# A change to a kernel

A Trainium2 kernel in Tile for eight cores. Each change is traced through the code before it is run; then its result is given, and at the end why.

## The inputs

From the reference program:

~~~python
D_MODEL = 2048
BATCH = 1
SEQ = 512
DEPTH = 1
MIX_WIDTH = D_MODEL
FOURIER_HEAD_DIM = 128
FOURIER_HEADS = (MIX_WIDTH // 2) // FOURIER_HEAD_DIM
FOURIER_WIDTH = FOURIER_HEADS * FOURIER_HEAD_DIM
GMLP_HEAD_DIM = 128
GMLP_HEADS = (MIX_WIDTH - FOURIER_WIDTH) // GMLP_HEAD_DIM
GMLP_WIDTH = GMLP_HEADS * GMLP_HEAD_DIM
CHUNK = 128
IN_WIDTH = FOURIER_WIDTH + 2 * GMLP_WIDTH
D_FF = (-(-8 * D_MODEL // (3 * 256))) * 256
EPS = 1e-6
kernel_name = "hybrid_fnet_gmlp_encoder_block"
_drawn_inputs = setup_float32
def setup_float32(seed: int = 0) -> dict:
    key = jax.random.key(0)
    ks = jax.random.split(key, 16)
    f32 = jnp.float32
    L = DEPTH
    x = jax.random.normal(ks[0], (BATCH, SEQ, D_MODEL), f32)
    norm_mix = 1.0 + 0.02 * jax.random.normal(ks[1], (L, D_MODEL), f32)
    w_in = jax.random.normal(ks[2], (L, D_MODEL, IN_WIDTH), f32) * D_MODEL ** -0.5
    w_fourier = jax.random.normal(ks[3], (L, FOURIER_HEADS, FOURIER_HEAD_DIM, FOURIER_HEAD_DIM), f32) * FOURIER_HEAD_DIM ** -0.5
    sgu_norm = 1.0 + 0.02 * jax.random.normal(ks[4], (L, GMLP_WIDTH), f32)
    w_spatial = jax.random.normal(ks[5], (L, GMLP_HEADS, CHUNK, CHUNK), f32) * CHUNK ** -0.5
    b_spatial = 1.0 + 0.02 * jax.random.normal(ks[6], (L, GMLP_HEADS, CHUNK), f32)
    w_out = jax.random.normal(ks[7], (L, MIX_WIDTH, D_MODEL), f32) * MIX_WIDTH ** -0.5
    norm_ffn = 1.0 + 0.02 * jax.random.normal(ks[8], (L, D_MODEL), f32)
    w_gate = jax.random.normal(ks[9], (L, D_MODEL, D_FF), f32) * D_MODEL ** -0.5
    w_up = jax.random.normal(ks[10], (L, D_MODEL, D_FF), f32) * D_MODEL ** -0.5
    w_down = jax.random.normal(ks[11], (L, D_FF, D_MODEL), f32) * D_FF ** -0.5
    norm_final = 1.0 + 0.02 * jax.random.normal(ks[12], (D_MODEL,), f32)
    return {"x": x, "norm_mix": norm_mix, "w_in": w_in, "w_fourier": w_fourier,
            "sgu_norm": sgu_norm, "w_spatial": w_spatial, "b_spatial": b_spatial,
            "w_out": w_out, "norm_ffn": norm_ffn, "w_gate": w_gate, "w_up": w_up,
            "w_down": w_down, "norm_final": norm_final}
def setup_float32(seed=0):
    import zlib
    import numpy as np
    out = dict(_drawn_inputs(seed))
    spreads = {}
    factors = {'norm_mix': 3.354,
     'sgu_norm': 24.09,
     'b_spatial': 22.946,
     'norm_ffn': 13.978,
     'norm_final': 8.474}
    for name, (base, spread) in spreads.items():
        noise = np.random.default_rng([zlib.crc32(name.encode()), seed]).standard_normal(out[name].shape)
        drawn = base * np.exp(spread * noise) if base else spread * noise
        out[name] = __import__('jax').numpy.asarray(drawn.astype(out[name].dtype))
    for name, factor in factors.items():
        out[name] = (out[name] * factor).astype(out[name].dtype)
    return out
def setup_inputs():
    return {k: jnp.asarray(v).astype(jnp.bfloat16) for k, v in setup_float32(0).items()}
~~~

## The kernel

This version passes the check below.

~~~python
import numpy as np
import ml_dtypes
import concourse.bass as bass
from concourse import mybir
from concourse.replica_groups import get_hbm_peer
BF = mybir.dt.bfloat16
F32 = mybir.dt.float32
I32 = mybir.dt.int32
AF = mybir.ActivationFunctionType
ALU = mybir.AluOpType
ET = mybir.EngineType
ALL = ("core_a", "core_b", "hbm")
COLS = ("hbm", "core_a", "core_b")
GROUPS = [list(range(8))]
D = 2048
EPS = 1e-6
HS = 257
def input_shard_spec():
    return {
        "x": (None, None, "hbm"),
        "w_in": (None, "hbm", None),
        "norm_mix": (None, "hbm"),
        "w_fourier": (None, ALL, None, None),
        "sgu_norm": (None, ALL),
        "w_spatial": (None, ALL, None, None),
        "b_spatial": (None, ALL, None),
        "w_out": (None, None, COLS),
        "w_gate": (None, None, ALL),
        "w_up": (None, None, ALL),
        "w_down": (None, None, COLS),
        "norm_ffn": (None, COLS),
        "norm_final": (COLS,),
    }
def kernel(tc, ins, outs):
    nc = tc.nc
    out = outs[0]
    x = ins["x"]
    w_in = ins["w_in"]
    kk = [np.concatenate([[256], np.arange(0, 256, 4)]), np.arange(2, 256, 4), np.concatenate([np.arange(1, 256, 4), np.arange(3, 256, 4)])]
    sign = np.where(kk[2] % 4 == 1, -1.0, 1.0)[None, :]
    co, si = ([f(2.0 * np.pi * ((np.arange(128)[:, None] * k[None, :]) % 512) / 512.0) for k in kk] for f in (np.cos, np.sin))
    cs_np = np.concatenate([co[0], si[0], co[1], si[1], co[2], sign * si[2], si[2], -sign * co[2]], axis=1)
    d = np.arange(128)
    ang = 2.0 * np.pi * ((d[:, None] * d[None, :]) % 128) / 128.0
    dft_np = np.concatenate([np.cos(ang), np.sin(ang), cs_np], axis=1).astype(ml_dtypes.bfloat16)
    dft_d = nc.inline_tensor(dft_np, name="dft")
    NDFT = dft_np.shape[1]
    with (
        tc.tile_pool(name="const", bufs=1) as cp,
        tc.tile_pool(name="ps", bufs=1, space=bass.MemoryType.PSUM) as pp,
    ):
        dft = cp.tile([128, NDFT], BF, name="dft")
        ch = dft[:, 0:256]
        ident_t = cp.tile([128, 128], BF, name="ident_t")
        ident = ident_t[:]
        ident2 = cp.tile([128, 64], BF, name="ident2")
        gains = cp.tile([8, 128], BF, name="gains")
        gffn = cp.tile([2, 128], BF, name="gffn")
        gF = cp.tile([128, 2], F32, name="gF")
        gT = cp.tile([128, 8], F32, name="gT")
        wf = cp.tile([128, 128], BF, name="wf")
        wsp = cp.tile([128, 128], BF, name="wsp")
        wspT = cp.tile([128, 128], BF, name="wspT")
        chwf = cp.tile([128, 384], BF, name="chwf")
        b_bc = cp.tile([128, 128], BF, name="b_bc")
        g_sgu_b = cp.tile([128, 1], BF, name="g_sgu_b")
        g_sgu = cp.tile([128, 1], F32, name="g_sgu")
        gfin = cp.tile([128, 256], BF, name="gfin")
        ones = cp.tile([128, 128], BF, name="ones")
        warm = cp.tile([128, 512], BF, name="warm")
        wj = cp.tile([128, 4], F32, name="wj")
        nhalf = cp.tile([128, 4], F32, name="nhalf")
        epst = cp.tile([128, 1], F32, name="epst")
        wgu = cp.tile([128, 16, 1408], BF, name="wgu")
        wd = cp.tile([128, 5, 8, 256], BF, name="wd")
        wdh = cp.tile([128, 4, 256], BF, name="wdh")
        x2a = [cp.tile([128, 8, 512], BF, name=f"x2a{c}") for c in range(2)]
        x2own = [cp.tile([128, 512], BF, name=f"x2own{c}") for c in range(2)]
        ssx_all = cp.tile([128, 8, 4], F32, name="ssx_all")
        ss2_all = cp.tile([128, 8, 4], F32, name="ss2_all")
        sq2 = [cp.tile([128, 512], BF, name=f"sq2{c}") for c in range(2)]
        ss2own = cp.tile([128, 4], F32, name="ss2own")
        ssv_all = cp.tile([128, 8, 4], F32, name="ssv_all")
        ssv = cp.tile([128, 4], F32, name="ssv")
        rstd_bc = cp.tile([128, 512], F32, name="rstd_bc")
        rstd2_bc = cp.tile([128, 512], F32, name="rstd2_bc")
        def bank(i, shape=(128, 512), dtype=F32, name=None):
            return pp.tile(list(shape), dtype, tag=f"b{i}", name=name or f"bank{i}")
        def split_hl(hl, dgi, src, lo):
            nc.vector.tensor_copy(hl[0:64, 0, :], src[0:64])
            nc.vector.tensor_copy(hl[0:64, 1, :], src[64:128])
            nc.vector.tensor_copy(lo[:], src)
            nc.vector.tensor_tensor(out=hl[64:128, 0, :], in0=src[0:64], in1=lo[0:64], op=ALU.subtract)
            nc.vector.tensor_tensor(out=hl[64:128, 1, :], in0=src[64:128], in1=lo[64:128], op=ALU.subtract)
            nc.vector.tensor_tensor(out=dgi[:], in0=ident2[:].unsqueeze(1).unsqueeze(1).to_broadcast([128, 4, 2, 64]),
                                    in1=hl[:].rearrange("p s t -> p t s").unsqueeze(3).to_broadcast([128, 4, 2, 64]), op=ALU.mult)
        def diag_bc(dst, ps, dgi, evac):
            nc.tensor.matmul(ps[:], lhsT=ones[:], rhs=dgi[:].rearrange("p t s q -> p (t s q)"), start=True, stop=True)
            evac(dst, ps[:])
        def rsqrt_mean(dst, src, n, tmp, cols):
            nc.vector.tensor_scalar(out=tmp, in0=src, scalar1=1.0 / n, scalar2=EPS, op0=ALU.mult, op1=ALU.add)
            nc.gpsimd.tensor_tensor(out=dst, in0=tmp, in1=nhalf[:, 0:cols], op=ALU.pow)
        with tc.manual_schedule():
            nc.vector.memset(ones[:], 1.0)
            nc.vector.memset(nhalf[:], -0.5)
            nc.vector.memset(epst[:], EPS)
            nc.gpsimd.affine_select(out=ident, in_=ones[:], pattern=[[-1, 128]], compare_op=ALU.is_equal, fill=0.0, base=0, channel_multiplier=1)
            with tc.tile_pool(name="p1", bufs=1) as p1:
              mixf = p1.tile([128, 8, 512], BF, name="mixf")
              mixg = p1.tile([128, 8, 512], BF, name="mixg")
              other = {z: p1.tile([128, 512], BF, name=f"other_{z}") for z in "vua"}
              with tc.collective(
                    replica_groups=GROUPS,
                    shared_outs=[ssx_all[:], ssv_all[:], mixf[:], mixg[:], x2a[0][:], x2a[1][:]] + [o[:] for o in other.values()],
                    sems=14,
                    stream="a",
              ) as cc:
                wo = p1.tile([128, 16, 256], BF, name="wo")
                yf = p1.tile([128, 513], BF, name="yf")
                yg = p1.tile([128, 512], BF, name="yg")
                xs = p1.tile([128, 4, 1024], BF, name="xs")
                xo = p1.tile([128, 4, 256], BF, name="xo")
                xT = p1.tile([128, 8, 512], BF, name="xT")
                wz = {z: p1.tile([128, 8, 256], BF, name=f"w_{z}") for z in "vua"}
                part = {z: p1.tile([128, 2, 512], BF, name=f"part_{z}") for z in "vua"}
                rad = p1.tile([128, 4, 128], BF, name="rad")
                gev = p1.tile([128, 2, 128], BF, name="gev")
                sqj = [p1.tile([128, 256], BF, name=f"sqj{t}") for t in range(4)]
                ssx = p1.tile([128, 4], F32, name="ssx")
                sst = p1.tile([128, 4], F32, name="sst")
                rstd = p1.tile([128, 4], F32, name="rstd")
                hl = p1.tile([128, 2, 4], BF, name="hl")
                rlo = p1.tile([128, 4], BF, name="rlo")
                a_sb = p1.tile([128, 4, 128], BF, name="a_sb")
                v_pre = p1.tile([128, 4, 128], F32, name="v_pre")
                v_sb = p1.tile([128, 4, 128], BF, name="v_sb")
                vn = p1.tile([128, 4, 128], BF, name="vn")
                uv_c = p1.tile([128, HS], BF, name="uv_c")
                uv_s = p1.tile([128, HS], BF, name="uv_s")
                dg = p1.tile([128, 4, 2, 64], BF, name="dg")
                ut = [p1.tile([128, 256], F32, name=f"ut{b}") for b in range(2)]
                uT = p1.tile([128, 512], BF, name="uT")
                tmpv = p1.tile([128, 4], F32, name="tmpv")
                rstdv = p1.tile([128, 4], F32, name="rstdv")
                svb = p1.tile([128, 512], BF, name="svb")
                x2g = [p1.tile([128, 512], BF, name=f"x2g{c}") for c in range(2)]
                grp_a = nc.scalar.partition_id() // 2
                nc.scalar.dma_start(out=wz["a"][:, 0:4, :], in_=w_in[0].rearrange("(k p) n -> p k n", p=128)[:, 0:4, bass.ds(grp_a * 256, 256)])
                nc.scalar.activation(wj[:], nhalf[:], AF.Gelu_apprx_tanh)
                nc.scalar.dma_start(out=gffn[:], in_=ins["norm_ffn"][0, :].rearrange("(k p) -> k p", p=128))
                nc.vector.memset(warm[:], 0.0)
                wps = bank(2, name="wps")
                for i in range(5):
                    nc.tensor.matmul(wps[:], lhsT=warm[:, 0:128], rhs=warm[:], start=True, stop=True)
                wiv = w_in[0].rearrange("(k p) n -> p k n", p=128)
                xv = x[0].rearrange("(t p) d -> p t d", p=128)
                wov = ins["w_out"][0].rearrange("(k p) n -> p k n", p=128)
                wgv = ins["w_gate"][0].rearrange("(h g c p) n -> p c g h n", p=128, c=2, h=2)
                wuv = ins["w_up"][0].rearrange("(h g c p) n -> p c g h n", p=128, c=2, h=2)
                wgu_v = wgu[:].rearrange("p (c g h) n -> p c g h n", c=2, h=2)
                def load(out_, in_, gate=None):
                    dma = nc.sync.dma_start(out=out_, in_=in_)
                    if gate is not None:
                        tc.add_manual_dep(dma.ins, gate.ins.name, mybir.DependencyInfo(mybir.DependencyClass.Sync, mybir.DependencyReason.DATA), reason="load order")
                def load_gu(c, h, cols, src, lo, hi, gate=None):
                    load(wgu_v[:, c, :, h, cols:cols + hi - lo], src[:, c, :, h, lo:hi], gate)
                def load_first(c, h, gate=None):
                    load_gu(c, h, 640, wgv, 0, 64, gate)
                    load_gu(c, h, 0, wgv, 64, 448)
                    load_gu(c, h, 704, wuv, 0, 320)
                def load_rest(c, gate=None):
                    for h in range(2):
                        load_gu(c, h, 384, wgv, 448, 704, gate)
                        load_gu(c, h, 1024, wuv, 320, 704)
                def load_x(j):
                    nc.sync.dma_start(out=xs[:, :, j * 256:(j + 1) * 256], in_=xv[:, :, j * 256:(j + 1) * 256])
                load_x(0)
                nc.sync.dma_start(out=gains[:], in_=ins["norm_mix"][0, :].rearrange("(k p) -> k p", p=128))
                load_x(1)
                load_x(2)
                grp = nc.sync.partition_id() // 2
                pid_v = nc.vector.partition_id()
                half_v = pid_v % 2
                grp_v = pid_v // 2
                def load_w(z, k0, n, gate=None):
                    load(wz[z][:, k0:k0 + n, :], wiv[:, k0:k0 + n, bass.ds(grp * 256 + {"a": 0, "u": 1024, "v": 2048}[z], 256)], gate)
                load_x(3)
                load_w("a", 4, 4)
                load_w("v", 0, 4)
                load_w("v", 4, 4)
                def send_pair(key, dst, src):
                    sem = cc.sems[key]
                    for arm in tc.SwitchCoreId([ET.Pool], n=128):
                        peer = get_hbm_peer(arm.pa)
                        cc.remote_dma(dst, src(1 - arm.logical % 2), remote_sem=sem, pid=peer.peer_pid,
                                      routing_id=peer.peer_routing_id, dma_engine_mask=peer.peer_dma_mask)
                    cc.wait_inc(sem, 16, acquire=[dst])
                def gather(dst, src, sem):
                    inc = cc.remote_dma_broadcast_einops(dst, src, remote_sem=cc.sems[sem], repeat="R p f -> S p R f")
                    cc.wait_inc(cc.sems[sem], inc, acquire=[dst])
                gps = bank(3, (128, 8), BF, name="gps")
                a_ps = [bank(i, (128, 2, 256), name="a_ps") for i in (0, 1)]
                v_ps = [bank(i, (128, 2, 256), name="v_ps") for i in (2, 3)]
                def transposes(k):
                    tp = bank(4 + k % 4, (128, 512), BF, name="tp")
                    for t in range(4):
                        nc.tensor.transpose(tp[:, t * 128:(t + 1) * 128], xs[:, t, k * 128:(k + 1) * 128], ident)
                    if k == 0:
                        nc.tensor.transpose(gps[:], gains[:], ident_t[0:8, 0:8])
                        nc.vector.tensor_copy(gT[:], gps[:])
                    if k % 2 == 0:
                        nc.scalar.activation(xT[:, k, :], tp[:], AF.Copy, scale=gT[:, k:k + 1])
                    else:
                        nc.vector.tensor_scalar(out=xT[:, k, :], in0=tp[:], scalar1=gT[:, k:k + 1], scalar2=None, op0=ALU.mult)
                def mm_tok(z, ps, k):
                    for t in range(4):
                        nc.tensor.matmul(ps[t // 2][:, t % 2, :], lhsT=xT[:, k, t * 128:(t + 1) * 128], rhs=wz[z][:, k, :], start=(k == 0 and t % 2 == 0), stop=(k == 7), skip_group_check=True)
                def mm_u(b, k):
                    for e in range(2):
                        nc.tensor.matmul(u_ps[b][:, e, :], lhsT=wz["u"][:, k, e * 128:(e + 1) * 128], rhs=xT[:, k, b * 256:(b + 1) * 256], start=(k == 0 and e == 0), stop=(k == 7), skip_group_check=True)
                def evac_tok(key, z, ps):
                    pv = part[z][:].rearrange("p e (t d) -> p e t d", t=4)
                    for t in (0, 2, 1, 3):
                        src = ps[t // 2][:, t % 2, :].rearrange("p (e d) -> p e d", e=2)
                        if t < 2:
                            nc.scalar.activation(pv[:, :, t, :], src, AF.Copy, scale=rstd[:, t:t + 1])
                        else:
                            last = nc.vector.tensor_scalar(out=pv[:, :, t, :], in0=src, scalar1=rstd[:, t:t + 1], scalar2=None, op0=ALU.mult)
                    send_pair(key, other[z][:], lambda e: part[z][:, e, :])
                    return last
                def own(dst, z, lo=0, hi=512):
                    nc.vector.tensor_tensor(out=dst, in0=part[z][:, bass.ds(half_v, 1), lo:hi].rearrange("p e n -> p (e n)"), in1=other[z][:, lo:hi], op=ALU.add)
                for step in ("t0", "t1", "t2", "a0", "t3", "a1", "t4", "t5", "a2", "a3", "t6", "t7", "a4", "a5", "a6", "a7"):
                    k = int(step[1])
                    if step == "t5":
                        for t in range(4):
                            if t % 2:
                                gate = nc.scalar.activation(sqj[t][:], xs[:, t, bass.ds(grp_a * 256, 256)], AF.Square, accum_out=ssx[:, t:t + 1])
                            else:
                                own_x = xs[:, t, bass.ds(grp_v * 256, 256)]
                                nc.vector.scalar_tensor_tensor(out=sqj[t][:], in0=own_x, scalar=1.0, in1=own_x, op0=ALU.mult, op1=ALU.mult, accum_out=ssx[:, t:t + 1])
                        gather(ssx_all[:], ssx[:], 4)
                        load(dft[:], dft_d[:, :])
                        load(wf[:], ins["w_fourier"][0, 0], gate)
                        nc.sync.dma_start(out=wsp[:], in_=ins["w_spatial"][0, 0])
                        load_w("u", 0, 4)
                        load_w("u", 4, 4)
                        load(wo[:, 0:4, :], wov[:, 0:4, :])
                    if step[0] == "t":
                        transposes(k)
                    else:
                        mm_tok("a", a_ps, k)
                nc.vector.tensor_tensor(out=ident2[:], in0=ident[:, 0:64], in1=ident[:, 64:128], op=ALU.add)
                nc.vector.tensor_copy(xo[:], xs[:, :, bass.ds(grp_v * 256, 256)])
                nc.vector.tensor_reduce(out=sst[:], in_=ssx_all[:].rearrange("p r t -> p t r"), axis=mybir.AxisListType.X, op=ALU.add)
                rsqrt_mean(rstd[:], sst[:], D, sst[:], 4)
                gate = evac_tok(0, "a", a_ps)
                load(wo[:, 4:8, :], wov[:, 4:8, :], gate)
                load(wo[:, 8:16, :], wov[:, 8:16, :])
                nc.sync.dma_start(out=b_bc[:], in_=ins["b_spatial"][0, 0:1, :].to_broadcast([128, 128]))
                nc.sync.dma_start(out=g_sgu_b[:], in_=ins["sgu_norm"][0, :].rearrange("(p o) -> p o", o=1))
                load_gu(0, 0, 640, wgv, 0, 64)
                split_hl(hl, dg, rstd[:], rlo)
                for k in range(8):
                    mm_tok("v", v_ps, k)
                own(a_sb[:].rearrange("p t d -> p (t d)"), "a")
                nc.vector.tensor_tensor(out=rad[:, 0:2, :], in0=a_sb[:, 0:2, :], in1=a_sb[:, 2:4, :], op=ALU.add)
                nc.vector.tensor_tensor(out=rad[:, 2:4, :], in0=a_sb[:, 0:2, :], in1=a_sb[:, 2:4, :], op=ALU.subtract)
                nc.vector.tensor_tensor(out=gev[:, 0, :], in0=rad[:, 0, :], in1=rad[:, 1, :], op=ALU.add)
                nc.vector.tensor_tensor(out=gev[:, 1, :], in0=rad[:, 0, :], in1=rad[:, 1, :], op=ALU.subtract)
                evac_tok(1, "v", v_ps)
                cw = bank(7, (128, 256), name="cw")
                nc.tensor.matmul(cw[:, 0:128], lhsT=ch[:, 0:128], rhs=wf[:], start=True, stop=True)
                nc.tensor.matmul(cw[:, 128:256], lhsT=ch[:, 128:256], rhs=wf[:], start=True, stop=True)
                nc.scalar.activation(chwf[:, 0:256], cw[:], AF.Copy, scale=1.0 / 256.0)
                psc = bank(4, (128, HS), name="psc")
                pss = bank(5, (128, HS), name="pss")
                def dft_mm(ps, i):
                    def mm(c0, n, lhsT, col, start, stop):
                        nc.tensor.matmul(ps[:, c0:c0 + n], lhsT=lhsT, rhs=dft[:, 256 + col:256 + col + n], start=start, stop=stop, skip_group_check=True)
                    mm(0, 65, gev[:, 0, :], 65 * i, True, False)
                    mm(65, 64, gev[:, 1, :], 130 + 64 * i, False, False)
                    mm(129, 128, rad[:, 2, :], 258 + 256 * i, False, False)
                    mm(129, 128, rad[:, 3, :], 386 + 256 * i, False, True)
                dft_mm(psc, 0)
                nc.scalar.copy(uv_c[:], psc[:])
                nc.scalar.activation(chwf[:, 256:384], cw[:, 128:256], AF.Copy, scale=-1.0 / 256.0)
                dft_mm(pss, 1)
                nc.vector.tensor_copy(uv_s[:], pss[:])
                u_ps = [bank(i, (128, 2, 256), name="u_ps") for i in (0, 1)]
                for k in range(4):
                    mm_u(0, k)
                psm = bank(7, (128, HS), name="psm")
                psp = bank(4, (128, HS), name="psp")
                nc.tensor.matmul(psm[:], lhsT=chwf[:, 0:128], rhs=uv_c[:], start=True, stop=False)
                nc.tensor.matmul(psp[:], lhsT=chwf[:, 0:128], rhs=uv_c[:], start=True, stop=False)
                nc.tensor.matmul(psm[:], lhsT=chwf[:, 256:384], rhs=uv_s[:], start=False, stop=True)
                nc.tensor.matmul(psp[:], lhsT=chwf[:, 128:256], rhs=uv_s[:], start=False, stop=True)
                by_k = "p (j lo hi) -> p hi lo j"
                of_ps = "p (hi lo j) -> p hi lo j"
                nc.scalar.copy(yf[:, 0:256].rearrange(by_k, lo=2, hi=2), psm[:, 1:257].rearrange(of_ps, lo=2, hi=2))
                nc.scalar.copy(yf[:, 512:256:-1].rearrange(by_k, lo=2, hi=2), psp[:, 1:257].rearrange(of_ps, lo=2, hi=2))
                nc.scalar.copy(yf[:, 256:257], psm[:, 0:1])
                gather(mixf[:, :, 0:256], yf[:, 0:256], 6)
                for b in range(2):
                    own(v_pre[:, 2 * b:2 * b + 2, :].rearrange("p t d -> p (t d)"), "v", 256 * b, 256 * b + 256)
                    nc.scalar.activation(v_sb[:, 2 * b:2 * b + 2, :], v_pre[:, 2 * b:2 * b + 2, :], AF.Gelu_apprx_tanh)
                for t in range(4):
                    gate_v = nc.vector.scalar_tensor_tensor(out=sqj[t][:, 0:128], in0=v_sb[:, t, :], scalar=1.0, in1=v_sb[:, t, :], op0=ALU.mult, op1=ALU.mult, accum_out=ssv[:, t:t + 1])
                gather(ssv_all[:], ssv[:], 5)
                gather(mixf[:, :, 256:512], yf[:, 256:512], 7)
                load_gu(0, 0, 0, wgv, 64, 448, gate_v)
                for k in range(4, 6):
                    mm_u(0, k)
                rb = bank(6, name="rb")
                diag_bc(rstd_bc[:], rb, dg, nc.scalar.copy)
                for k in range(6, 8):
                    mm_u(0, k)
                wt = bank(5, (128, 128), BF, name="wt")
                nc.tensor.transpose(wt[:], wsp[:], ident)
                nc.scalar.copy(wspT[:], wt[:])
                gfp = bank(2, (128, 2), BF, name="gfp")
                nc.tensor.transpose(gfp[:], gffn[:], ident_t[0:2, 0:2])
                nc.scalar.copy(gF[:], gfp[:])
                def u_part(b, e):
                    return nc.vector.tensor_tensor(out=part["u"][:, e, b * 256:b * 256 + 256], in0=u_ps[b + e][:, 0, :] if b else u_ps[0][:, e, :],
                                                   in1=rstd_bc[:, b * 256:b * 256 + 256], op=ALU.mult)
                u_part(0, 0)
                u_part(0, 1)
                nc.vector.tensor_reduce(out=tmpv[:], in_=ssv_all[:].rearrange("p r t -> p t r"), axis=mybir.AxisListType.X, op=ALU.add)
                rsqrt_mean(rstdv[:], tmpv[:], 1024, tmpv[:], 4)
                nc.vector.tensor_copy(g_sgu[:], g_sgu_b[:])
                u_ps.append(bank(4, (128, 1, 256), name="u_ps"))
                for e in range(2):
                    for k in range(8):
                        nc.tensor.matmul(u_ps[1 + e][:, 0, :], lhsT=wz["u"][:, k, e * 128:(e + 1) * 128], rhs=xT[:, k, 256:512], start=(k == 0), stop=(k == 7))
                    gate = u_part(1, e)
                send_pair(2, other["u"][:], lambda e: part["u"][:, e, :])
                for t in range(4):
                    if t % 2:
                        nc.scalar.activation(vn[:, t, :], v_sb[:, t, :], AF.Copy, scale=rstdv[:, t:t + 1])
                    else:
                        nc.vector.tensor_scalar(out=vn[:, t, :], in0=v_sb[:, t, :], scalar1=rstdv[:, t:t + 1], scalar2=None, op0=ALU.mult)
                ops = {(0, 0): 2, (0, 1): 3, (1, 0): 6, (1, 1): 7}
                ops = {ch_: bank(i, (128, 256), name="ops") for ch_, i in ops.items()}
                order = [(0, 0), (1, 0), (0, 1), (1, 1)]
                def residual(c, h):
                    for t in range(2):
                        nc.tensor.matmul(ops[c, h][:, t * 128:(t + 1) * 128], lhsT=xo[:, 2 * h + t, c * 128:(c + 1) * 128], rhs=ident, start=(t == 0), stop=False, skip_group_check=True)
                def proj(c, h, mix, base, stop=False, rs=range(8)):
                    for r in rs:
                        nc.tensor.matmul(ops[c, h][:], lhsT=wo[:, base + r, c * 128:(c + 1) * 128], rhs=mix[:, r, h * 256:h * 256 + 256], start=False, stop=(stop and r == 7), skip_group_check=True)
                for c, h in order:
                    residual(c, h)
                proj(0, 0, mixf, 0, rs=range(4))
                sv = bank(5, name="sv")
                for t in range(4):
                    nc.tensor.matmul(sv[:, t * 128:(t + 1) * 128], lhsT=vn[:, t, :], rhs=wspT[:], start=True, stop=True)
                proj(0, 0, mixf, 0, rs=range(4, 8))
                proj(1, 0, mixf, 0)
                for b in range(2):
                    sl = slice(b * 256, b * 256 + 256)
                    own(ut[b][:], "u", b * 256, b * 256 + 256)
                    nc.scalar.activation(uT[:, sl], ut[b][:], AF.Gelu_apprx_tanh)
                    nc.vector.scalar_tensor_tensor(
                        out=svb[:, sl].rearrange("p (n q) -> p n q", n=2), in0=sv[:, sl].rearrange("p (n q) -> p n q", n=2),
                        scalar=g_sgu[:], in1=b_bc[:].unsqueeze(1).to_broadcast([128, 2, 128]), op0=ALU.mult, op1=ALU.add)
                    gate = nc.vector.tensor_tensor(out=yg[:, sl], in0=svb[:, sl], in1=uT[:, sl], op=ALU.mult)
                    gather(mixg[:, :, sl], yg[:, sl], 8 + b)
                proj(0, 1, mixf, 0)
                proj(1, 1, mixf, 0)
                load_gu(0, 0, 704, wuv, 0, 320, gate)
                for c, h in order:
                    sl = slice(h * 256, h * 256 + 256)
                    proj(c, h, mixg, 8, stop=True)
                    gate = nc.vector.tensor_scalar(out=x2g[c][:, sl], in0=ops[c, h][:], scalar1=gF[:, c:c + 1], scalar2=None, op0=ALU.mult)
                    if (c, h) != (1, 0):
                        gather(x2a[c][:, :, sl], x2g[c][:, sl], 10 + 2 * c + h)
                    if (c, h) == (0, 1):
                        gather(x2a[1][:, :, 0:256], x2g[1][:, 0:256], 12)
                    nc.scalar.activation(sq2[c][:, sl], ops[c, h][:], AF.Square)
                    nc.scalar.copy(x2own[c][:, sl], ops[c, h][:])
                    if (c, h) == (0, 0):
                        load_gu(0, 1, 640, wgv, 0, 64, gate)
                        load_gu(0, 1, 0, wgv, 64, 448)
                    if (c, h) == (0, 1):
                        load_gu(0, 1, 704, wuv, 0, 320, gate)
                for h in range(2):
                    load_first(1, h, gate)
            with tc.tile_pool(name="p2", bufs=1, reuse_waits="tile") as p2:
                acth = p2.tile([64, 8, 512], BF, name="acth")
                acth2 = p2.tile([128, 4, 512], BF, name="acth2")
                acta = [p2.tile([128, 8, 512], BF, name=f"acta{b}") for b in range(5)]
                fin = [p2.tile([128, 8, 256], BF, name=f"fin{t}") for t in range(4)]
                ss2 = p2.tile([128, 4], F32, name="ss2")
                rstd2 = p2.tile([128, 4], F32, name="rstd2")
                hl2 = p2.tile([128, 2, 4], BF, name="hl2")
                rlo2 = p2.tile([128, 4], BF, name="rlo2")
                dg2 = p2.tile([128, 4, 2, 64], BF, name="dg2")
                tgs = [p2.tile([128, 512], F32, name=f"tg{i}") for i in range(2)]
                sgs = [p2.tile([128, 512], BF, name=f"sg{i}") for i in range(2)]
                tus = [p2.tile([128, 512], BF, name=f"tu{i}") for i in range(2)]
                acts = [p2.tile([128, 512], BF, name=f"act{i}") for i in range(2)]
                pay = [p2.tile([128, 256], BF, name=f"pay{t}") for t in range(4)]
                fss = p2.tile([128, 8], F32, name="fss")
                fss_all = p2.tile([128, 4, 8, 2], F32, name="fss_all")
                junk = p2.tile([128, 256], F32, name="junk")
                fs = p2.tile([128, 4], F32, name="fs")
                frs = p2.tile([128, 4], F32, name="frs")
                with tc.collective(
                    replica_groups=GROUPS,
                    shared_outs=[ss2_all[:], fss_all[:], acth[:]] + [a[:] for a in acta] + [f[:] for f in fin],
                    sems=16,
                    stream="a",
                ) as cc:
                    for c in range(2):
                        load_rest(c)
                    nc.sync.dma_start(out=gfin[:], in_=ins["norm_final"][:].rearrange("(o n) -> o n", o=1).to_broadcast([128, 256]))
                    def gather(dst, src, sem):
                        inc = cc.remote_dma_broadcast_einops(dst, src, remote_sem=cc.sems[sem], repeat="R p f -> S p R f")
                        cc.wait_inc(cc.sems[sem], inc, acquire=[dst])
                    wdv = ins["w_down"][0].rearrange("(r q) n -> q r n", q=704)
                    wdhv = ins["w_down"][0].rearrange("(r two q) n -> two q r n", two=2, q=704)
                    nc.sync.dma_start(out=wdh[0:64, :, :], in_=wdhv[0, 0:64])
                    nc.sync.dma_start(out=wdh[64:128, :, :], in_=wdhv[1, 0:64])
                    for b in range(5):
                        nc.sync.dma_start(out=wd[:, b, :, :], in_=wdv[64 + b * 128:192 + b * 128])
                    def gu_mm(ps, kind, k, start, stop, sl=slice(0, 512)):
                        if kind == "h":
                            w = wgu[:, k, 640:768]
                        else:
                            g, b = kind
                            w = wgu[:, k, g * 768 + b * 128:g * 768 + b * 128 + 128]
                        nc.tensor.matmul(ps[:, sl], lhsT=w, rhs=x2a[k // 8][:, k % 8, sl], start=start, stop=stop, skip_group_check=True)
                    def finish_h(ps):
                        nc.vector.tensor_tensor(out=tgs[0][0:64], in0=ps[0:64], in1=rstd2_bc[0:64], op=ALU.mult)
                        nc.scalar.activation(sgs[0][0:64], tgs[0][0:64], AF.Silu)
                        nc.vector.tensor_tensor(out=tus[0][0:64], in0=ps[64:128], in1=rstd2_bc[64:128], op=ALU.mult)
                        nc.vector.tensor_tensor(out=acts[0][0:64], in0=sgs[0][0:64], in1=tus[0][0:64], op=ALU.mult)
                        inc = cc.remote_dma_broadcast_einops(acth[:], acts[0][0:64], remote_sem=cc.sems[0], repeat="R p f -> S p R f")
                        cc.wait_inc(cc.sems[0], inc, acquire=[acth[:]])
                        av = acth[:].rearrange("p (r two) f -> p r two f", two=2)
                        nc.sync.dma_start(out=acth2[0:64], in_=av[:, :, 0, :])
                        nc.sync.dma_start(out=acth2[64:128], in_=av[:, :, 1, :])
                    def finish_pair(b, g_ps, u_ps):
                        i = (b + 1) % 2
                        nc.vector.tensor_tensor(out=tgs[i][:], in0=g_ps[:], in1=rstd2_bc[:], op=ALU.mult)
                        nc.scalar.activation(sgs[i][:], tgs[i][:], AF.Silu)
                        nc.vector.tensor_tensor(out=tus[i][:], in0=u_ps[:], in1=rstd2_bc[:], op=ALU.mult)
                        nc.vector.tensor_tensor(out=acts[i][:], in0=sgs[i][:], in1=tus[i][:], op=ALU.mult)
                        inc = cc.remote_dma_broadcast_einops(acta[b][:], acts[i][:], remote_sem=cc.sems[1 + b], repeat="R p f -> S p R f")
                        cc.wait_inc(cc.sems[1 + b], inc, acquire=[acta[b][:]])
                    bk = {"h": 0, (0, 0): 1, (1, 0): 4, (0, 1): 5, (1, 1): 2, (0, 2): 3, (1, 2): 6, (0, 3): 0, (1, 3): 1, (0, 4): 4, (1, 4): 5}
                    ps = {}
                    first = ["h", (0, 0), (1, 0), (0, 1), (1, 1), (0, 2)]
                    for kind in first:
                        ps[kind] = bank(bk[kind], name="gu")
                    for slots, h in (((0, 2, 4, 6), 0), ((0, 2, 4, 6), 1), ((1, 3, 5, 7), 0), ((1, 3, 5, 7), 1)):
                        for k in slots:
                            for kind in first:
                                gu_mm(ps[kind], kind, k, k == 0 and h == 0, False, slice(h * 256, h * 256 + 256))
                        if h == 0 and slots[0] == 1:
                            st = bank(6, (128, 4), name="st")
                            for t in range(4):
                                for c in range(2):
                                    nc.tensor.matmul(st[:, t:t + 1], lhsT=sq2[c][:, t * 128:(t + 1) * 128], rhs=ones[:, 0:1], start=(c == 0), stop=(c == 1))
                            nc.vector.tensor_copy(ss2own[:], st[:])
                            gather(ss2_all[:], ss2own[:], 15)
                    nc.vector.tensor_reduce(out=ss2[:], in_=ss2_all[:].rearrange("p r t -> p t r"), axis=mybir.AxisListType.X, op=ALU.add)
                    rsqrt_mean(rstd2[:], ss2[:], D, ss2[:], 4)
                    rb2 = bank(7, name="rb2")
                    split_hl(hl2, dg2, rstd2[:], rlo2)
                    for k in range(8, 16):
                        for kind in first:
                            gu_mm(ps[kind], kind, k, False, k == 15)
                        if k == 13:
                            diag_bc(rstd2_bc[:], rb2, dg2, nc.scalar.copy)
                    finish_h(ps["h"])
                    finish_pair(0, ps[(0, 0)], ps[(1, 0)])
                    finish_pair(1, ps[(0, 1)], ps[(1, 1)])
                    for kind in [(1, 2), (0, 3), (1, 3), (0, 4), (1, 4)]:
                        ps[kind] = bank(bk[kind], name="gu")
                        for k in range(16):
                            gu_mm(ps[kind], kind, k, k == 0, k == 15)
                        if kind[0] == 1:
                            b = kind[1]
                            finish_pair(b, ps[(0, b)], ps[(1, b)])
                    osball = p2.tile([128, 4, 2, 4, 256], BF, name="osball")
                    blocks = [(0, 0, 256, 2), (1, 0, 256, 7), (2, 0, 256, 3), (3, 0, 128, 6), (3, 128, 256, 0)]
                    dps = [bank(b, (128, hi - lo), name="dps")[:] for t, lo, hi, b in blocks]
                    def down(i):
                        t, lo, hi, _ = blocks[i]
                        tok = slice(t * 128, t * 128 + 128)
                        def mm(lhs, rhs, stop=False):
                            nc.tensor.matmul(dps[i], lhsT=lhs, rhs=rhs, start=False, stop=stop, skip_group_check=True)
                        for j in range(4):
                            mm(acth2[:, j, tok], wdh[:, j, lo:hi])
                        for b in range(5):
                            for r in range(8):
                                mm(acta[b][:, r, tok], wd[:, b, r, lo:hi], stop=(b == 4 and r == 7))
                    def send_out(i):
                        t, lo, hi, _ = blocks[i]
                        col = 2 * t if lo == 0 else 2 * t + 1
                        nc.scalar.activation(junk[:, lo:hi], dps[i], AF.Square, accum_out=fss[:, col:col + 1])
                        if hi == 256:
                            w = 2 if lo else 1
                            gather(fss_all[:, t, :, 0:w], fss[:, 2 * t:2 * t + w], 11 + t)
                        nc.vector.tensor_tensor(out=pay[t][:, lo:hi], in0=dps[i], in1=gfin[:, lo:hi], op=ALU.mult)
                        gather(fin[t][:, :, lo:hi], pay[t][:, lo:hi], 6 + i)
                    def stats(t):
                        w = 2 if t == 3 else 1
                        nc.vector.tensor_reduce(out=fs[:, t:t + 1], in_=fss_all[:, t, :, 0:w], axis=mybir.AxisListType.XY, op=ALU.add)
                        nc.scalar.activation(fs[:, t:t + 1], fs[:, t:t + 1], AF.Sqrt, scale=1.0 / D, bias=epst[:])
                        nc.vector.reciprocal(frs[:, t:t + 1], fs[:, t:t + 1])
                    def finish_out(t):
                        src = fin[t][:].rearrange("p (g h) n -> p g h n", h=2)
                        rs = frs[:, t:t + 1]
                        nc.vector.tensor_scalar(out=osball[:, t, 0], in0=src[:, :, 0, :], scalar1=rs, scalar2=None, op0=ALU.mult)
                        nc.sync.dma_start(out=out[0, t * 128:(t + 1) * 128, 0:1024], in_=osball[:, t, 0].rearrange("p g n -> p (g n)"))
                        nc.scalar.activation(osball[:, t, 1, 2:4], src[:, 2:4, 1, :], AF.Copy, scale=rs)
                        nc.vector.tensor_scalar(out=osball[:, t, 1, 0:2], in0=src[:, 0:2, 1, :], scalar1=rs, scalar2=None, op0=ALU.mult)
                        (nc.scalar if t == 3 else nc.sync).dma_start(out=out[0, t * 128:(t + 1) * 128, 1024:2048], in_=osball[:, t, 1].rearrange("p g n -> p (g n)"))
                    for i, (t, lo, hi, _) in enumerate(blocks):
                        for c in range(2):
                            a, b = max(lo, c * 128), min(hi, c * 128 + 128)
                            if a < b:
                                nc.tensor.matmul(dps[i][:, a - lo:b - lo], lhsT=x2own[c][:, t * 128:(t + 1) * 128], rhs=ident, start=(a == lo), stop=False, skip_group_check=True)
                    for i, (t, lo, hi, _) in enumerate(blocks):
                        down(i)
                        if lo == 0 and t > 0:
                            stats(t - 1)
                        send_out(i)
                        if lo == 0 and t > 0:
                            finish_out(t - 1)
                    stats(3)
                    finish_out(3)
~~~

## The check

Each version is built for the chip and then run in the instruction-level simulator with its race detector on. The run must end, and the outputs must be finite and agree with the reference within bounds. A version can fail by a data race, a semaphore race, a deadlock, NaN or inf, wrong values, a read of memory that it has not written, or a refusal by the build. The simulator fills memory that was never written with NaN and refuses most reads of bytes that still belong to an earlier tile. Tile gives a tile its slot at its first write; tiles of one tag take their slots in the order in which the code first writes them, while other ready work may be reordered; a deadlock over slots is found when the kernel is built.

## Change 1, to the kernel above

~~~diff
--- before.py
+++ after.py
@@ -403,7 +403,7 @@
                 acts = [p2.tile([128, 512], BF, name=f"act{i}") for i in range(2)]
                 pay = [p2.tile([128, 256], BF, name=f"pay{t}") for t in range(4)]
                 fss = p2.tile([128, 8], F32, name="fss")
-                fss_all = p2.tile([128, 4, 8, 2], F32, name="fss_all")
+                fss_all = p2.tile([128, 4, 8, 3], F32, name="fss_all")
                 junk = p2.tile([128, 256], F32, name="junk")
                 fs = p2.tile([128, 4], F32, name="fs")
                 frs = p2.tile([128, 4], F32, name="frs")
@@ -413,18 +413,10 @@
                     sems=16,
                     stream="a",
                 ) as cc:
-                    for c in range(2):
-                        load_rest(c)
-                    nc.sync.dma_start(out=gfin[:], in_=ins["norm_final"][:].rearrange("(o n) -> o n", o=1).to_broadcast([128, 256]))
+                    load_rest(0)
                     def gather(dst, src, sem):
                         inc = cc.remote_dma_broadcast_einops(dst, src, remote_sem=cc.sems[sem], repeat="R p f -> S p R f")
                         cc.wait_inc(cc.sems[sem], inc, acquire=[dst])
-                    wdv = ins["w_down"][0].rearrange("(r q) n -> q r n", q=704)
-                    wdhv = ins["w_down"][0].rearrange("(r two q) n -> two q r n", two=2, q=704)
-                    nc.sync.dma_start(out=wdh[0:64, :, :], in_=wdhv[0, 0:64])
-                    nc.sync.dma_start(out=wdh[64:128, :, :], in_=wdhv[1, 0:64])
-                    for b in range(5):
-                        nc.sync.dma_start(out=wd[:, b, :, :], in_=wdv[64 + b * 128:192 + b * 128])
                     def gu_mm(ps, kind, k, start, stop, sl=slice(0, 512)):
                         if kind == "h":
                             w = wgu[:, k, 640:768]
@@ -466,8 +458,16 @@
                                     nc.tensor.matmul(st[:, t:t + 1], lhsT=sq2[c][:, t * 128:(t + 1) * 128], rhs=ones[:, 0:1], start=(c == 0), stop=(c == 1))
                             nc.vector.tensor_copy(ss2own[:], st[:])
                             gather(ss2_all[:], ss2own[:], 15)
-                    nc.vector.tensor_reduce(out=ss2[:], in_=ss2_all[:].rearrange("p r t -> p t r"), axis=mybir.AxisListType.X, op=ALU.add)
+                    gate = nc.vector.tensor_reduce(out=ss2[:], in_=ss2_all[:].rearrange("p r t -> p t r"), axis=mybir.AxisListType.X, op=ALU.add)
                     rsqrt_mean(rstd2[:], ss2[:], D, ss2[:], 4)
+                    load_rest(1, gate)
+                    nc.sync.dma_start(out=gfin[:], in_=ins["norm_final"][:].rearrange("(o n) -> o n", o=1).to_broadcast([128, 256]))
+                    wdv = ins["w_down"][0].rearrange("(r q) n -> q r n", q=704)
+                    wdhv = ins["w_down"][0].rearrange("(r two q) n -> two q r n", two=2, q=704)
+                    nc.sync.dma_start(out=wdh[0:64, :, :], in_=wdhv[0, 0:64])
+                    nc.sync.dma_start(out=wdh[64:128, :, :], in_=wdhv[1, 0:64])
+                    for b in range(5):
+                        nc.sync.dma_start(out=wd[:, b, :, :], in_=wdv[64 + b * 128:192 + b * 128])
                     rb2 = bank(7, name="rb2")
                     split_hl(hl2, dg2, rstd2[:], rlo2)
                     for k in range(8, 16):
@@ -486,7 +486,7 @@
                             b = kind[1]
                             finish_pair(b, ps[(0, b)], ps[(1, b)])
                     osball = p2.tile([128, 4, 2, 4, 256], BF, name="osball")
-                    blocks = [(0, 0, 256, 2), (1, 0, 256, 7), (2, 0, 256, 3), (3, 0, 128, 6), (3, 128, 256, 0)]
+                    blocks = [(0, 0, 256, 2), (1, 0, 256, 7), (2, 0, 256, 3), (3, 0, 128, 6), (3, 128, 192, 0), (3, 192, 256, 1)]
                     dps = [bank(b, (128, hi - lo), name="dps")[:] for t, lo, hi, b in blocks]
                     def down(i):
                         t, lo, hi, _ = blocks[i]
@@ -500,31 +500,40 @@
                                 mm(acta[b][:, r, tok], wd[:, b, r, lo:hi], stop=(b == 4 and r == 7))
                     def send_out(i):
                         t, lo, hi, _ = blocks[i]
-                        col = 2 * t if lo == 0 else 2 * t + 1
+                        col = t + (lo >= 128) + (lo >= 192)
                         nc.scalar.activation(junk[:, lo:hi], dps[i], AF.Square, accum_out=fss[:, col:col + 1])
                         if hi == 256:
-                            w = 2 if lo else 1
-                            gather(fss_all[:, t, :, 0:w], fss[:, 2 * t:2 * t + w], 11 + t)
+                            w = 3 if lo else 1
+                            gather(fss_all[:, t, :, 0:w], fss[:, t:t + w], 12 + t if t < 3 else 11)
                         nc.vector.tensor_tensor(out=pay[t][:, lo:hi], in0=dps[i], in1=gfin[:, lo:hi], op=ALU.mult)
                         gather(fin[t][:, :, lo:hi], pay[t][:, lo:hi], 6 + i)
                     def stats(t):
-                        w = 2 if t == 3 else 1
+                        w = 3 if t == 3 else 1
                         nc.vector.tensor_reduce(out=fs[:, t:t + 1], in_=fss_all[:, t, :, 0:w], axis=mybir.AxisListType.XY, op=ALU.add)
                         nc.scalar.activation(fs[:, t:t + 1], fs[:, t:t + 1], AF.Sqrt, scale=1.0 / D, bias=epst[:])
                         nc.vector.reciprocal(frs[:, t:t + 1], fs[:, t:t + 1])
                     def finish_out(t):
                         src = fin[t][:].rearrange("p (g h) n -> p g h n", h=2)
                         rs = frs[:, t:t + 1]
-                        nc.vector.tensor_scalar(out=osball[:, t, 0], in0=src[:, :, 0, :], scalar1=rs, scalar2=None, op0=ALU.mult)
-                        nc.sync.dma_start(out=out[0, t * 128:(t + 1) * 128, 0:1024], in_=osball[:, t, 0].rearrange("p g n -> p (g n)"))
+                        def store(queue, h, g0, g1):
+                            queue.dma_start(out=out[0, t * 128:(t + 1) * 128, h * 1024 + g0 * 256:h * 1024 + g1 * 256],
+                                            in_=osball[:, t, h, g0:g1].rearrange("p g n -> p (g n)"))
                         nc.scalar.activation(osball[:, t, 1, 2:4], src[:, 2:4, 1, :], AF.Copy, scale=rs)
-                        nc.vector.tensor_scalar(out=osball[:, t, 1, 0:2], in0=src[:, 0:2, 1, :], scalar1=rs, scalar2=None, op0=ALU.mult)
-                        (nc.scalar if t == 3 else nc.sync).dma_start(out=out[0, t * 128:(t + 1) * 128, 1024:2048], in_=osball[:, t, 1].rearrange("p g n -> p (g n)"))
+                        pieces = [(0, 0, 2), (0, 2, 4), (1, 0, 2)] if t == 3 else [(0, 0, 4), (1, 0, 2)]
+                        for h, g0, g1 in pieces:
+                            nc.vector.tensor_scalar(out=osball[:, t, h, g0:g1], in0=src[:, g0:g1, h, :], scalar1=rs, scalar2=None, op0=ALU.mult)
+                            if t == 3:
+                                store(nc.sync, h, g0, g1)
+                        if t == 3:
+                            store(nc.scalar, 1, 2, 4)
+                        else:
+                            store(nc.sync, 0, 0, 4)
+                            store(nc.sync, 1, 0, 4)
                     for i, (t, lo, hi, _) in enumerate(blocks):
                         for c in range(2):
                             a, b = max(lo, c * 128), min(hi, c * 128 + 128)
                             if a < b:
-                                nc.tensor.matmul(dps[i][:, a - lo:b - lo], lhsT=x2own[c][:, t * 128:(t + 1) * 128], rhs=ident, start=(a == lo), stop=False, skip_group_check=True)
+                                nc.tensor.matmul(dps[i][:, a - lo:b - lo], lhsT=x2own[c][:, t * 128:(t + 1) * 128], rhs=ident[:, a - c * 128:b - c * 128], start=(a == lo), stop=False, skip_group_check=True)
                     for i, (t, lo, hi, _) in enumerate(blocks):
                         down(i)
                         if lo == 0 and t > 0:
~~~

### Trace

1. Hunks in order.
 - `fss_all` grows from [128,4,8,2] to [128,4,8,3] F32.
 - `load_rest(1)` and the loads of `gfin`, `wdh` and `wd` move below the `ss2` reduce, with `gate` on the first piece of each half.
 - `blocks` has six entries; the last 128 columns of t=3 split into 128:192 on bank 0 and 192:256 on bank 1.
 - `send_out` gets a new `col`, a new `w`, and semaphore index `12 + t if t < 3 else 11`; the line `6 + i` stays, with i now reaching 5.
 - `stats` uses w=3 for t=3.
 - `finish_out` gets `store` and splits the work of t=3.
 - The residual matmul slices `ident`.

2. Space. `fss_all` grows from 256 to 384 bytes per partition. The big p2 tiles are `acta` 40960, `fin` 16384, `osball` 16384, `acth` 8192, `acth2` 4096; with the rest p2 is near 101,000 bytes. The const pool, with `wgu` 45056, `wd` 20480 and `x2a` 16384, is near 99,000. About 195 KiB against roughly 208 leaves room for 128 bytes.

3. Does any matmul now read `wgu` before its load? The k 0..7 passes use only `first`: "h" 640:768, (0,0) 0:128, (1,0) 768:896, (0,1) 128:256, (1,1) 896:1024, (0,2) 256:384. `load_first` writes 640:704, 0:384 and 704:1024, which covers them for both c. `load_rest` writes 384:640 and 1024:1408. Their first reader is kind (1,2) at 1024:1152, after the k 8..15 loop and so after the moved `load_rest(1, gate)`. `wdh` and `wd` are first read in `down`, and `gfin` in `send_out`, both later. Every write still precedes its read in the code.

4. Can the gated load hang the sync queue? The wait is on the `ss2` reduce. That needs `ss2_all`, gathered from `ss2own`, which needs the `st` matmuls. Those sit after PE passes that need only `load_first` and the x2 gathers. Those loads are all ahead of the gate on the queue, along with `load_rest(0)`. The `acth2` DMAs come behind it, and nothing ahead of the gate needs them. There is no cycle.

5. PSUM banks. Bank 1 is used by (0,0), then (1,3), then `dps[5]`. The last reader of (1,3) is `finish_pair(3)` on the vector and scalar engines, which depends on nothing from `down`. The first write of `dps[5]` is its residual matmul, which only waits for that release. Bank 0 goes "h", (0,3), `dps[4]` in the same way. The banks 2,7,3,6,0,1 are distinct.

6. Residual arithmetic. Block 0: c=0 gives a=0, b=128, `ident[:, 0:128]`, start True; c=1 gives a=128, b=256, `ident[:, 0:128]`, start False. Block 3 (0:128) takes only c=0. Block 4 takes only c=1 with a=128, b=192, `ident[:, 0:64]`, output 0:64, start True. Block 5 takes only c=1 with a=192, b=256, `ident[:, 64:128]`, output 0:64, start True. Each bank opens with one start matmul, and `down` adds with rhs `lo:hi` of the same width. The values are right.

7. Statistics columns. `col` is 0,1,2,3,4,5 for the six blocks. Gathers fire at `hi == 256`: i=0,1,2 send `fss[:, t:t+1]`, and i=5 sends `fss[:, 3:6]` into `fss_all[:, 3, :, 0:3]`. Columns 3 and 4 were written by blocks 3 and 4. `stats(3)` sums 8×3 values. No unwritten column is read.

8. Semaphores. With i running 0..5, `6 + i` is 6,7,8,9,10,11. The statistics take 12,13,14 for t=0,1,2 and 11 for t=3. The others are 0 for `acth`, 1..5 for `acta`, and 15 for `ss2_all`. That is seventeen gathers over sixteen semaphores, so index 11 appears twice, both in `send_out(5)`: `gather(fss_all[:, 3, :, 0:3], ...)` and `gather(fin[3][:, :, 192:256], ...)`. Before the change the five fin gathers used 6..10 and the statistics 11..14, all separate.

9. Is the second use of 11 ordered after the first wait? Each gather is a broadcast from every core to every core, followed by `wait_inc(cc.sems[sem], inc, acquire=[dst])`. On one core the two sends depend on different producers: `fss` on the scalar Square, `pay` on the vector multiply. The semaphore on core B counts arrivals from all cores without telling the payload. Suppose fast core A has sent both fss and pay while slow core C has not delivered its fss to B. A's pay increment then fills the place of C's fss increment, and B's first wait passes. The Trainium skill's DMA page describes this for two DMAs in flight on one semaphore: the later one's completions fill the earlier one's count, and it asks for one semaphore per in-flight slot.

10. Could the local wait between the two sends close this? Even if core A issues its pay only after its own fss wait, that wait shows only that every fss landed at A. C's fss may still be in flight to B, because DMA completions are unordered across engines and destinations. Nothing printed between the two gathers is a handshake from B to A: both are in one call with only a vector multiply between them. How `wait_inc` splits counts is not printed, but cumulative targets would not tell the sources apart either. `stats(3)` could read `fss_all` too early as the consequence.

11. `finish_out`. For t<3 the sync stores of 0:4 at h=0 and h=1 follow both the scalar write of `osball[:, t, 1, 2:4]` and the vector writes. For t=3 the pieces cover h=0 0:2 and 2:4, h=1 0:2, and the scalar queue stores 2:4. Output columns are `h * 1024 + g0 * 256` onward: 0:512, 512:1024, 1024:1536, 1536:2048, disjoint and complete.

12. Weighing. Loads, banks, columns and stores close. What stands is semaphore 11, raised by two broadcasts from eight cores with no ordering between one core's first wait and another's second send. The same pair exists on every schedule, so the race detector should meet it. Expected result: a semaphore race on index 11, with an early `fss_all` read as its effect.

Verdict before the run: it fails with a semaphore race (chance of passing: 9 in 100).

### Result

The version failed with a semaphore race.

~~~text
concourse.bass_interp.WorkerRaceCondition: Worker process crashed during simulation: 1 (exit code 1), 2 (exit code 1), 4 (exit code 1), 7 (exit code 1), 8 (exit code 1)
Worker 2 raised bass_rust.SemaphoreRace: DVE (I-4526) waits for semaphore $112 collective_11_88 >= 32, which can be met by core 2 (I-1668) (incremented it to 18), core 7 (I-1668) (incremented it to 20), core 7 (I-1671) (incremented it to 22), core 2 (I-1671) (incremented it to 24), core 6 (I-1668) (incremented it to 26), core 6 (I-1671) (incremented it to 28), core 5 (I-1668) (incremented it to 30), core 5 (I-1671) (incremented it to 32) and also by core 2 (I-1671) (incremented it to 24), core 6 (I-1668) (incremented it to 26), core 6 (I-1671) (incremented it to 28), core 5 (I-1668) (increment [cut]
(The other workers' errors are in this exception's `raised`, and on stderr.)
~~~

## Trying a fix

Steps 8 and 9 found it: DVE (I-4526) on core 2 waits for 32 on collective_11_88, met by mixed I-1668 and I-1671, likely the `fss` and `pay` sends. The message is cut. The statistics need another slot; 15's first wait precedes any core's `acta` send, hence this one.

~~~diff
--- before.py
+++ after.py
@@ -505,5 +505,5 @@
                         if hi == 256:
                             w = 3 if lo else 1
-                            gather(fss_all[:, t, :, 0:w], fss[:, t:t + w], 12 + t if t < 3 else 11)
+                            gather(fss_all[:, t, :, 0:w], fss[:, t:t + w], 12 + t if t < 3 else 15)
                         nc.vector.tensor_tensor(out=pay[t][:, lo:hi], in0=dps[i], in1=gfin[:, lo:hi], op=ALU.mult)
                         gather(fin[t][:, :, lo:hi], pay[t][:, lo:hi], 6 + i)
~~~

Index 11 keeps only the last `fin` broadcast. On 15, each receiver's reduce of `ss2_all` precedes its `acta` sends, and every core's last `down` needs `acta` from all eight before `fss[:, 3:6]` exists, so its increments follow the first wait everywhere. `sems=16` and the space stay as they are. The risks are a detector that loses this long chain, or a fault in the new loads or stores that the race hid; both seem small. Chance of passing: 88 in 100.

The patched version passed the check.

The run confirms that the last `fss` broadcast on slot 15 passes the detector; it was not run on a chip. The patch cures the fault, adding no wait and giving up nothing of the change; moving the last `fin` broadcast to 15 instead is open. The try's "on core 2" is unsupported: the message names Worker 2, and a Worker 8 exists. "precedes any core's `acta` send" holds only for the waiting core's own sends. That its ids are the two sends remains a guess.

## Why change 1 failed

A count names no sender or payload, and a broadcast's increment it did not count is safe only if ordered after the wait or after the increments counted. Before the change every gather of this collective had its own slot. After it, the last `fss` broadcast and the last `fin` broadcast both raised index 11, with neither order between them across cores.

A chip could be harmed as well: the Trainium skill's DMA page reports stale reads on trn2, in one test program, when two DMAs in flight shared a semaphore, and `stats(3)` could sum unfinished data (not run).

The trace in hindsight. The forecast was right. Steps 8 and 9 decided it.

Step 5 is false in "on the vector and scalar engines": in `finish_pair` only vector multiplies read the PSUM tiles, and the scalar Silu reads `tgs`. Its conclusion on the bank stands. Steps 3 and 4 also name the wrong loader: `load_first` is called only with c=1, and the c=0 columns that the k 0..7 passes read come from separate `load_gu(0, ...)` calls. Those calls write the same columns and also precede the gate on the sync queue, so both conclusions stand.

Step 10 left open how waits split counts, and supposed a local wait between the two sends. `wait_inc` by default holds no engine; later accesses to the buffers in `acquire` wait for the count, but neither the vector multiply nor the second send accesses `fss_all`, so that local wait does not exist.

The patched version still has seventeen gathers on sixteen slots. Slot 15 is used twice, but the `acta` exchange puts every core's second send after every core's first wait, which slot 11 lacked.

To carry over. When a block is added to a loop whose semaphore index is `base + i`, list every index used in that collective. Two broadcasts may share a slot only if, at each receiver, every increment of the second is ordered after the first wait or after all the increments that this wait counts, or if every dependent waits for their combined count.
